# A change to a kernel

A Trainium2 kernel in raw Bass. Each change is traced through the code before it is run; then its result is given, and at the end why.

## The inputs

From the reference program:

~~~python
D_MODEL = 1024
BATCH = 1
SEQ = 256
DEPTH = 2
CHUNK = 64
N_MIXERS = 2
D_FF = 2816
PLE_DIM = 256
S5_GROUP = 16
S5_GROUPS = D_MODEL // S5_GROUP
S5_STATE = 64
SB_HEAD_DIM = 64
SB_HEADS = D_MODEL // SB_HEAD_DIM
Q_BLOCK = 128
N_A = (DEPTH + 1) // 2
N_B = DEPTH // 2
EPS = 1e-6
DT_MIN = 1e-3
DT_MAX = 1e-1
kernel_name = 'hybrid_s5_stickbreaking_macaron'
_drawn_inputs = setup_inputs
def setup_inputs(seed: int = 0) -> dict:
    key = jax.random.key(seed)
    ks = jax.random.split(key, 32)
    f32 = jnp.float32
    nrm = lambda k, shape, s: jax.random.normal(k, shape, f32) * s
    gain = lambda k, shape: 1.0 + 0.02 * jax.random.normal(k, shape, f32)
    d_in = D_MODEL ** -0.5
    a_im0 = math.pi * jnp.arange(S5_STATE, dtype=f32)
    return {
        'x': jax.random.normal(ks[0], (BATCH, SEQ, D_MODEL), f32),
        'p': jax.random.normal(ks[1], (DEPTH, BATCH, SEQ, PLE_DIM), f32),
        'ffn1_norm': gain(ks[2], (DEPTH, D_MODEL)),
        'ffn1_w1': nrm(ks[3], (DEPTH, D_MODEL, D_FF), d_in),
        'ffn1_w3': nrm(ks[4], (DEPTH, D_MODEL, D_FF), d_in),
        'ffn1_w2': nrm(ks[5], (DEPTH, D_FF, D_MODEL), D_FF ** -0.5),
        'mix_norm': gain(ks[6], (DEPTH, D_MODEL)),
        'ffn2_norm': gain(ks[7], (DEPTH, D_MODEL)),
        'ffn2_w1': nrm(ks[8], (DEPTH, D_MODEL, D_FF), d_in),
        'ffn2_w3': nrm(ks[9], (DEPTH, D_MODEL, D_FF), d_in),
        'ffn2_w2': nrm(ks[10], (DEPTH, D_FF, D_MODEL), D_FF ** -0.5),
        'ple_norm': gain(ks[11], (DEPTH, D_MODEL)),
        'ple_proj': nrm(ks[12], (DEPTH, PLE_DIM, D_MODEL), PLE_DIM ** -0.5),
        'ple_gate': nrm(ks[13], (DEPTH, D_MODEL, D_MODEL), d_in),
        's5_w_in': nrm(ks[14], (N_A, D_MODEL, D_MODEL), d_in),
        's5_a_re': -0.5 + 0.01 * jax.random.normal(ks[15], (N_A, S5_GROUPS, S5_STATE), f32),
        's5_a_im': a_im0 + 0.01 * jax.random.normal(ks[16], (N_A, S5_GROUPS, S5_STATE), f32),
        's5_log_dt': jax.random.uniform(ks[17], (N_A, S5_GROUPS), f32,
                                        math.log(DT_MIN), math.log(DT_MAX)),
        's5_b_re': nrm(ks[18], (N_A, S5_GROUPS, S5_STATE, S5_GROUP), (2 * S5_GROUP) ** -0.5),
        's5_b_im': nrm(ks[19], (N_A, S5_GROUPS, S5_STATE, S5_GROUP), (2 * S5_GROUP) ** -0.5),
        's5_c_re': nrm(ks[20], (N_A, S5_GROUPS, S5_GROUP, S5_STATE), S5_STATE ** -0.5),
        's5_c_im': nrm(ks[21], (N_A, S5_GROUPS, S5_GROUP, S5_STATE), S5_STATE ** -0.5),
        's5_d': jax.random.normal(ks[22], (N_A, D_MODEL), f32),
        's5_w_glu': nrm(ks[23], (N_A, D_MODEL, 2 * D_MODEL), d_in),
        'sb_w_qkv': nrm(ks[24], (N_B, D_MODEL, 3 * D_MODEL), d_in),
        'sb_w_o': nrm(ks[25], (N_B, D_MODEL, D_MODEL), d_in),
        'final_norm': gain(ks[26], (D_MODEL,)),
    }
def setup_inputs(seed=0):
    import zlib
    import numpy as np
    out = dict(_drawn_inputs(seed))
    spreads = {}
    factors = {'ffn1_norm': 5.244,
     'mix_norm': 12.838,
     'ffn2_norm': 6.251,
     'ple_norm': 64.0,
     's5_a_re': 64.0,
     's5_b_re': 3.119,
     's5_b_im': 3.188,
     's5_c_re': 3.149,
     's5_c_im': 3.158,
     'final_norm': 7.837}
    for name, (base, spread) in spreads.items():
        noise = np.random.default_rng([zlib.crc32(name.encode()), seed]).standard_normal(out[name].shape)
        drawn = base * np.exp(spread * noise) if base else spread * noise
        out[name] = __import__('jax').numpy.asarray(drawn.astype(out[name].dtype))
    for name, factor in factors.items():
        out[name] = (out[name] * factor).astype(out[name].dtype)
    return out
~~~

## The kernel

This version passes the check below. Parts that the changes do not touch are left out, as marked.

~~~python
from contextlib import ExitStack
import concourse.bass as bass
from concourse import mybir
F32 = mybir.dt.float32
F32R = mybir.dt.float32r
BF16 = mybir.dt.bfloat16
ALU = mybir.AluOpType
ACT = mybir.ActivationFunctionType
P = 128
EPS = 1e-6
HALF = [0, 0, 1, 0, 1, 0, 1, 0, 1, 0]
TURN = 6.28125, 0.0019354820251464844, -1.7484556e-07
# ... lines 13 to 17 left out
        self.n0 = first_chunk
        self.u = operand
        self.f = ffn
        self.e = gates
        self.q = ples
CHUNKS = {"ffn1": 66, "ffn2": 66, "s5": 24, "attn": 32, "ple": 10, "final": 0}
SETS = {"ffn1": 1, "ffn2": 1, "s5": 2, "attn": 2, "ple": 1, "final": 0}
KINDS = [("ffn1", 0), ("s5", 0), ("ffn2", 0), ("ple", 0), ("ffn1", 1), ("attn", 1), ("ffn2", 1), ("ple", 1), ("final", 1)]
FFN_IN_TWO = 68
def plan(kinds):
    stages, n, u, f, e, q = [], 0, 0, 0, 0, 0
    for index, (kind, layer) in enumerate(kinds):
        stages.append(Stage(kind, layer, index, n, u, f, e, q))
        e, q = e + 4 * (kind in ("s5", "ple")), q + (kind == "ple")
        n, u, f = n + CHUNKS[kind], u + SETS[kind], f + (kind[:3] == "ffn")
        if kind[:3] == "ffn" and index:
            n += FFN_IN_TWO - CHUNKS[kind]
    return stages, n
def hybrid_trunk(nc, x, p, ffn1_norm, ffn1_w1, ffn1_w3, ffn1_w2, mix_norm, ffn2_norm, ffn2_w1, ffn2_w3, ffn2_w2,
                 ple_norm, ple_proj, ple_gate, s5_w_in, s5_a_re, s5_a_im, s5_log_dt, s5_b_re, s5_b_im,
                 s5_c_re, s5_c_im, s5_d, s5_w_glu, sb_w_qkv, sb_w_o, final_norm, out, kinds=KINDS):
    _, T, D = x.shape
    DFF = ffn1_w1.shape[2]
    KD = D // P
# ... lines 42 to 48 stand in the diff
    MASKED = -1e30
    H, S = s5_b_re.shape[3], s5_b_re.shape[2]
    NQ = D // (2 * H)
    TAU, NC = 4, T // 4
    QG = 8
    STEPS = NH + 2
    DEPTH = 3
    norms = [ffn1_norm, mix_norm, ffn2_norm, ple_norm]
    norm_of = {"ffn1": 0, "s5": 1, "attn": 1, "ffn2": 2, "ple": 3}
    ffn_weights = {"ffn1": (ffn1_w1, ffn1_w3, ffn1_w2), "ffn2": (ffn2_w1, ffn2_w3, ffn2_w2)}
    with ExitStack() as ctx:
        top = [-(-nc.sbuf_base // 32) * 32]
        spot = {}
        def sb(name, shape, dt=F32, at=None):
            size = 2 if dt == BF16 else 4
            for d in shape[1:]:
                size *= d
            if at is None:
                at = top[0]
                top[0] += -(-size // 32) * 32
            spot[name] = at
            return nc.alloc_sbuf_tensor_at(name, shape, dt, offset=at)
        def sem(name):
# ... lines 72 to 78 stand in the diff
        squares = sb("squares", [P, 2, 2, T])
        square_sum = sb("square_sum", [P, 2, T])
        mean_sq = sb("mean_sq", [P, TB])
        r_col = sb("r_col", [P, TB])
        minus_half = sb("minus_half", [P, TB])
        r_diag = sb("r_diag", [P, TB, P])
        r_row = sb("r_row", [P, T])
        gain_rows = sb("gain_rows", [9 * KD, P])
        gain = sb("gain", [P, 9 * KD])
        a_n = sb("a_n", [P, 2, T])
        b_n = sb("b_n", [P, 2, T])
        silu = sb("silu", [P, 2, T])
        prod = sb("prod", [P, 2, T])
        g_hi = sb("g_hi", [P, 2, 2, T], F32R)
        g_lo = sb("g_lo", [P, 2, 2, T], F32R)
        rows_in = sb("rows_in", [P, TB, D], at=spot["g_hi"])
        p_rows = sb("p_rows", [P, TB, T])
        s5_rows = sb("s5_rows", [NQ, 4, P])
        skip = sb("skip", [P, NQ // 4, 2 * H], at=spot["p_rows"])
        p_hi = sb("p_hi", [P, 2, T], F32R)
        p_lo = sb("p_lo", [P, 2, T], F32R)
# ... lines 100 to 106 left out
        half_1 = spot["op_both"] + 2 * KD * T * 4, spot["op_both"] + 3 * KD * T * 4
# ... lines 108 to 110 left out
        z_ops = sb("z_ops", [P, 2, NB, 4, T], F32R, at=spot["w_in_state"])
# ... lines 112 to 114 left out
        dense = sb("dense", [P, 2, 2, NQ * H], at=spot["turn"])
        within = [sb(f"within{i}", [P, NQ // 2, P], at=half_1[1 - i]) for i in range(2)]
        x_scaled = sb("x_scaled", [P, KD, T], at=half_1[0])
        u_steps = sb("u_steps", [P, NQ, NC], at=spot["g_hi"])
        b_in = sb("b_in", [P, 2, NQ, H], at=half_1[0])
        c_in = sb("c_in", [P, 2, NQ, H], at=half_1[0] + 2 * NQ * H * 4)
        c_rows = sb("c_rows", [P, KD, 2, S], at=half_1[1])
        tmp = sb("tmp", [P, 2, NQ * 32], at=spot["decay"])
        small = sb("small", [P, 32, NQ], at=spot["p_hi"])
        scratch = sb("scratch", [P, 2, 512], at=spot["p_hi"])
        dt_rows = sb("dt_rows", [NQ, 2])
        g_all = sb("g_all", [P, 2 * NG, 2, T], F32R, at=mixer)
        low_part = sb("low_part", [P, 2, 2, T], at=mixer + 16 * NG * T)
        kT = sb("kT", [P, KD, T], at=mixer)
        qT = sb("qT", [P, KD, T], at=mixer + 4 * KD * T)
        val = sb("val", [P, TB, D], at=mixer + 8 * KD * T)
        HW = T + P
        z_abs, z_exp, z_log, drop, att = (sb(name, [P, DEPTH, HW], at=mixer + 12 * KD * T + 4 * DEPTH * HW * i)
                                           for i, name in enumerate(("z_abs", "z_exp", "z_log", "drop", "att")))
        drop_both = sb("drop_both", [P, DEPTH, 2, HW], F32R, at=mixer + 12 * KD * T + 20 * DEPTH * HW)
# ... lines 135 to 137 left out
        bank = [ctx.enter_context(nc.psum_tensor(f"bank{b}", [P, 2, T], F32)) for b in range(2)]
        stat = ctx.enter_context(nc.psum_tensor("stat", [P, 512], F32))
        misc = ctx.enter_context(nc.psum_tensor("misc", [P, 512], F32))
        raw_landed = [sem(f"raw_landed{s}") for s in range(RING)]
        hi_done, lo_done, pe_done = sem("hi_done"), sem("lo_done"), sem("pe_done")
# ... lines 143 to 196 left out
        silu_done, prod_done = sem("silu_done"), sem("prod_done")
        g_hi_done, g_lo_done = sem("g_hi_done"), sem("g_lo_done")
# ... lines 199 to 205 left out
        def a_chunk(w, half, col):
            return w[half * 512:(half + 1) * 512, col].rearrange("(k p) c -> p k c", p=P)
        def slot_a(buf, n):
            return buf[:, n % RING, :].rearrange("p (k c) -> p k c", k=4)
        GATE, OUT = 0, 1
        GLU = [(w, j, half) for half in range(2) for j in range(NB) for w in (GATE, OUT) if (w, j) != (OUT, NB - 1)] + \
              [(OUT, NB - 1, half) for half in range(2)]
        glu_bank = [[bank[0], bank[1], acc[2], stat], [acc[0], acc[1], acc[3], misc]]
# ... lines 214 to 237 left out
        def peeled(nxt):
            return 3 if nxt.kind == "s5" else 1
        HALVES_AT = [(2, 5), (3, 2), (3, 6), (4, 4), (5, 2), (5, 6), (6, 4), (7, 2)]
        def block_at(c):
            i = c - (CHUNKS["ffn1"] - 4 - NQ // 2 + 1)
            return i if 0 <= i < NQ // 2 else None
        def block_rows(b, c):
            return within[b].rearrange("p (i c) x -> p i c x", c=4)[:, :, c, :]
        def operand(u, k):
            if u in z_set:
                return [z_ops[:, i, k // 2, k % 2, :] for i in range(2)]
            return op_hi[:, HALF[u], k, :], op_lo[:, HALF[u], k, :]
        OUT_ORDER = [(j, half) for half in range(2) for j in range(NB)]
        out_bank = [bank[0], bank[1], stat.rearrange("p (k t) -> p k t", k=2), misc.rearrange("p (k t) -> p k t", k=2)]
        ple_bank = [acc[2], acc[0], acc[1], acc[2]]
        last_bank = [acc[2][:, 0, :], bank[0][:, 0, :]]
        proj_bank = [bank[0], bank[1], misc.rearrange("p (k t) -> p k t", k=2), acc[3]]
        val_bank = [[t.rearrange("p a t -> p (a t)") for t in pair] for pair in ((bank[0], bank[1]), (acc[2], acc[3]))]
        z_bank = [misc] + [acc[b].rearrange("p a t -> p (a t)") for b in (0, 1, 3)]
        Z_BANKS = len(z_bank)
        o_bank = acc[2][:, 0, :]
        block = ctx.enter_context(nc.Block())
# ... lines 260 to 267 stand in the diff
                sp.dma_start(dst, src).then_inc(raw_landed[slot], 16)
            def load_s5_parameters():
                sp.dma_start(s5_rows[:, 0, :], s5_a_re[0].rearrange("(q e) p -> q (e p)", e=2)).then_inc(s5_landed, 16)
                sp.dma_start(s5_rows[:, 1, :], s5_a_im[0].rearrange("(q e) p -> q (e p)", e=2)).then_inc(s5_landed, 16)
                sp.dma_start(dt_rows[:, :], s5_log_dt[0].rearrange("(q e) -> q e", e=2)).then_inc(s5_landed, 16)
                sp.dma_start(s5_rows[0:KD, 3, :], s5_d[0].rearrange("(k c) -> k c", k=KD)).then_inc(s5_landed, 16)
                for i, c in enumerate((s5_c_re, s5_c_im)):
                    sp.dma_start(c_rows[:, :, i], c[0].rearrange("(k g) h p -> (g h) k p", k=KD)).then_inc(c_landed, 16)
            def load_b(i):
                src = (s5_b_re, s5_b_im)[i][0].rearrange("(q e) p h -> (e p) q h", e=2)
                sp.dma_start(b_in[:, i], src).then_inc(b_landed, 16)
            def load_ffn(st):
# ... lines 280 to 289 stand in the diff
                    load_s5_parameters()
                load(st.n0 + 3, (st.n0 + 3) % RING, a_chunk(w3, 1, slice(0, 256)), True)
                load_b(0)
                load(st.n0 + 4, (st.n0 + 4) % RING, a_chunk(w1, 0, slice(256, 512)), True)
                load_b(1)
# ... lines 295 to 301 stand in the diff
                    down(n + 4, s + 4, g - 1)
                down(st.n0 + 6 * NG - 2, st.n0 + 6 * NG - 2, NG - 1)
            def load_ffn_in_two(st):
                w1, w3, w2 = (w[st.layer] for w in ffn_weights[st.kind])
                n = st.n0
                for g in range(NG):
                    for w in (w1, w3):
                        load_group(n, w, 256 * g)
                        n += 2
                for j in range(NB):
                    for c in range(6):
                        src = w2[512 * c:min(512 * c + 512, DFF), 256 * j:256 * j + 256].rearrange("(k p) c -> p k c", p=P)
                        load(n, n % RING, src, True)
                        n += 1
            def load_group(n, w, col):
                for half in range(2):
                    load(n + half, (n + half) % RING, a_chunk(w, half, slice(col, col + 256)), True)
            def load_ple(st):
                for kt in range(2):
                    load(st.n0 + kt, (st.n0 + kt) % RING, ple_proj[st.layer, kt * P:(kt + 1) * P, :], False)
                for j in range(NB):
                    load_group(st.n0 + 2 + 2 * j, ple_gate[st.layer], 256 * j)
            def load_s5(st):
                for j in range(NB):
                    load_group(st.n0 + 2 * j, s5_w_in[0], 256 * j)
                for i, (which, j, half) in enumerate(GLU):
                    n, col = st.n0 + 8 + i, (D if which == GATE else 0) + 256 * j
                    load(n, n % RING, a_chunk(s5_w_glu[0], half, slice(col, col + 256)), True)
            def load_attn(st):
                w = sb_w_qkv[0]
                for i in range(8):
                    n, half, kk = st.n0 + i, i // 4, i % 4
                    src = w[256 * kk:256 * kk + 256, 2 * D + 512 * half:2 * D + 512 * half + 512]
                    load(n, n % RING, src.rearrange("(k p) c -> p k c", p=P), True)
# ... lines 336 to 338 left out
                for i, (j, half) in enumerate(OUT_ORDER):
                    n = st.n0 + 24 + i
                    load(n, n % RING, a_chunk(sb_w_o[0], half, slice(256 * j, 256 * j + 256)), True)
            for tb in range(TB):
                sp.dma_start(rows_in[:, tb, :], x[0, tb * P:(tb + 1) * P, :]).then_inc(rows_landed, 16)
            for st, nxt in zip(stages, stages[1:] + [None]):
                if nxt is not None and nxt.kind == "ple":
                    if any(o.kind == "s5" for o in stages):
                        sp.wait_ge(block_skip, 2)
                    if nxt.q:
                        sp.wait_ge(p_turned, nxt.q)
                    sp.dma_start(p_rows[:, :, :],
# ... lines 351 to 359 left out
                if st.kind == "final":
                    for tb in range(TB):
                        for half in range(2):
                            cols = slice(half * D // 2, (half + 1) * D // 2)
                            for i in range(2):
                                sp.wait_ge(out_rows[i], 2 * tb + half + 1)
                            sp.dma_start(out[0, tb * P:(tb + 1) * P, cols], rows_in[:, tb, cols]).then_inc(stored, 16)
                    sp.wait_ge(stored, 16 * 2 * TB)
# ... lines 368 to 518 left out
                        times_itself(new, cur)
                    cur, new, n = new, cur, 2 * n
                ts(decay[:, :, :], over(sm(mag), NC), 1.0, 0.0)
                pool.memset(decay[:, :, 0:1], 0.0).then_inc(turns_ready, 1)
            link(pool.memset(w_in_state[:, :, :, :, :, :], 0.0))
            tt(sm(31), ident[:, 0:32], ident[:, 32:64], ALU.add)
            tt(sm(31), sm(31), ident[:, 64:96], ALU.add)
            tt(sm(31), sm(31), ident[:, 96:128], ALU.add)
            for i in range(2):
                pool.memset(w_state_out[:, 0, 16 * i:16 * i + 16], 0.0).then_inc(state_zeroed, 1)
            for st in stages:
                norm(st.v)
                if st.v == 0 and any(o.kind == "s5" for o in stages):
                    s5_parameters()
                if st.kind == "attn":
                    attention()
        @block.scalar
        def _(act):
            for i, src in enumerate(norms):
                act.dma_start(gain_rows[2 * i * KD:2 * (i + 1) * KD, :], src.rearrange("l (k p) -> (l k) p", p=P))\
                    .then_inc(gains_landed if i else first_gain_landed, 16)
            act.dma_start(gain_rows[8 * KD:9 * KD, :], final_norm.rearrange("(k p) -> k p", p=P))\
# ... lines 541 to 547 stand in the diff
                if n < n_chunks:
                    split_hi(n, n % RING, n // RING + 1, width)
            def high_parts(v, u, b):
                act.wait_ge(x_new, 4 * v + b + 1)
                for k in (2 * b, 2 * b + 1):
                    act.activation(op_hi[:, HALF[u], k, :], xT[:, k, :], ACT.Copy,
                                   scale=gain_col(stages[v], k)).then_inc(op_hi_done, 1)
            def square(v, b):
                act.wait_ge(x_new, 4 * v + b + 1)
                if b >= 2 or v > 0:
                    act.wait_ge(squares_used, 4 * v + 2 * (b >= 2))
                act.activation(squares[:, b % 2], xT[:, 2 * b:2 * b + 2, :], ACT.Square).then_inc(squared, 1)
            def prep(v, u, banks=range(NB)):
                for b in banks:
                    if u is not None:
                        high_parts(v, u, b)
                    square(v, b)
            def ffn(st, nxt):
                n0, base = st.n0, NG * st.f
                def do_silu(g):
                    act.wait_ge(a_taken, base + g + 1)
                    if st.f or not isinstance(g, int) or g:
                        act.wait_ge(prod_done, base + g)
# ... lines 571 to 576 stand in the diff
                split(n0 + 4)
                c_take(0)
                split(n0 + 5)
# ... lines 580 to 589 stand in the diff
                            place_halves(HALVES_AT.index((g, j)))
                        if (g, j) == (2, 3):
                            zero_state(0)
                        if (g, j) == (2, 6):
                            zero_state(1)
                        if (g, j) == (4, 2):
                            first_state()
                def group(g):
                    n = g * 6 + (n0 - 2)
                    part(n, 2, g)
                    do_g_hi(g - 1, 0)
                    part(n, 3, g)
                    part(n, 4, g)
                    if nxt.kind == "s5" and isinstance(g, int) and g == 1:
                        c_take(1)
                    part(n, 5, g)
                    do_silu(g)
                    part(n, 6, g)
                    if not isinstance(g, int) or g < NG - 1:
                        part(n, 7, g)
                if nxt.kind == "s5":
# ... lines 611 to 617 stand in the diff
                n = n0 + 6 * (NG - 1) - 2
                do_g_hi(NG - 1, 1)
                part(n, 7, NG - 1)
                split(n + 8)
                prep(nxt.v, nxt.u if nxt.kind != "final" else None, [0, 1])
                split(n + 9)
                prep(nxt.v, nxt.u if nxt.kind != "final" else None, [2, 3])
            def ffn_in_two(st, nxt):
                n0, base = st.n0, NG * st.f
                def copy_low(h, n):
                    act.wait_ge(pe_done, n)
                    act.activation(low_part[:, h], pairs[h][:, :, 1, :], ACT.Copy).then_inc(low_copied, 1)
                for g in range(NG):
                    n = n0 + 4 * g
                    split(n + 3)
                    copy_low(0, n + 2)
                    if g == 0:
                        split(n + 4)
                        split(n + 5)
                    act.wait_ge(a_normed, NG * (st.f - 1) + g + 1)
                    act.activation(silu[:, :, :], a_n[:, :, :], ACT.Silu).then_inc(silu_done, 1)
# ... lines 639 to 710 left out
            def first_state():
                act.wait_ge(state_zeroed, 4)
                act.wait_ge(c_ready, 2)
                for e in range(2):
                    r = slice(64 * e, 64 * e + 64)
                    for part in range(2):
                        act.activation(w_state_out[r, part, :, 0, e, :], c_in[r, part], ACT.Copy).then_inc(state_first, 1)
            def place_halves(i):
                act.wait_ge(dense_ready, 2 * i + 2)
                for e in range(2):
                    r = slice(64 * e, 64 * e + 64)
# ... lines 722 to 731 left out
            def s5_blocks(c):
# ... lines 733 to 738 left out
                for quad in (2, 3):
                    r = slice(32 * quad, 32 * quad + 32)
# ... lines 741 to 749 left out
            def s5(st, nxt):
                n0, zu = st.n0, st.u + 1
                def place(j):
                    act.wait_ge(u_turned, j + 1)
                    act.activation(u_steps[:, 8 * j:8 * j + 8, :].rearrange("p q c -> p (q c)"),
                                   bank[j % 2].rearrange("p a t -> p (a t)"), ACT.Copy).then_inc(u_placed, 1)
# ... lines 756 to 765 left out
                for i in range(24):
# ... lines 767 to 771 left out
                    if i >= 8:
                        which, j, half = GLU[i - 8]
                        if half and which == GATE:
                            act.wait_ge(pe_done, n0 + i + 1)
# ... lines 776 to 783 left out
            def attention(st, nxt):
                n0, o_set = st.n0, st.u + 1
                split(n0 + 3)
                for half in range(2):
# ... lines 788 to 790 left out
                    act.wait_ge(pe_done, n0 + 4 * half + 4)
# ... lines 792 to 878 left out
        def _(dve):
            def split_lo(n, slot, width=1024):
                dve.wait_ge(hi_done, n + 1)
                dve.tensor_tensor(w_lo[:, slot, 0:width], raw[:, slot, 0:width], w_hi[:, slot, 0:width].bitcast(F32),
                                  ALU.subtract).then_inc(lo_done, 1)
            def split(n, width=1024):
                if n < n_chunks:
                    split_lo(n, n % RING, width)
# ... lines 887 to 957 left out
            def ffn(st, nxt):
                n0, base, v = st.n0, NG * st.f, st.v
                def take_a(n, g):
                    dve.wait_ge(pe_done, n + 1)
                    if st.f or not isinstance(g, int) or g:
                        dve.wait_ge(silu_done, base + g)
                    dve.tensor_tensor(a_n[:, :, :], bank[0][:, :, :], r_bc, ALU.mult).then_inc(a_taken, 1)
                def take_b(n, g):
                    dve.wait_ge(pe_done, n + 1)
                    dve.tensor_tensor(b_n[:, :, :], bank[1][:, :, :], r_bc, ALU.mult).then_inc(b_taken, 1)
                    dve.wait_ge(silu_done, base + g + 1)
                    dve.wait_ge(b_taken, base + g + 1)
                    if st.f or not isinstance(g, int) or g:
                        dve.wait_ge(g_hi_done, base + g)
                    dve.tensor_tensor(prod[:, :, :], silu[:, :, :], b_n[:, :, :], ALU.mult).then_inc(prod_done, 1)
                def do_g_lo(g, half):
                    dve.wait_ge(g_hi_done, base + g + 1)
                    dve.tensor_tensor(g_lo[:, half], prod[:, :, :], g_hi[:, half].bitcast(F32), ALU.subtract)\
                        .then_inc(g_lo_done, 1)
                split(n0 + 3)
                stat_mean(v)
                split(n0 + 4)
                stat_diag(v)
                s5_angles()
                stat_row(v)
                dve.wait_ge(r_row_ready, v + 1)
                take_a(n0 + 1, 0)
                s5_squares()
                s5_inverse()
# ... lines 987 to 993 stand in the diff
                    n = g * 6 + (n0 - 2)
                    part(n, 2)
                    do_g_lo(g - 1, 0)
                    part(n, 3)
                    part(n, 4)
                    take_a(n + 1, g)
                    part(n, 5)
                    if isinstance(g, int) and g == NG - 1:
                        take_b(n + 3, g)
                        part(n, 6)
                    else:
# ... lines 1005 to 1011 stand in the diff
                n = n0 + 6 * (NG - 1) - 2
                do_g_lo(NG - 1, 1)
                part(n, 7)
                split(n + 8)
                residual_from_acc(nxt.v, nxt.u if nxt.kind != "final" else None, st.f, n + 9)
            def ffn_in_two(st, nxt):
                n0, base, v = st.n0, NG * st.f, st.v
                normed, summed = NG * (st.f - 1), NB * (st.f - 1)
                copied = (2 * NG + NB) * (st.f - 1)
                def sum_a(g):
                    dve.wait_ge(pe_done, n0 + 4 * g + 2)
                    dve.wait_ge(low_copied, copied + 2 * g + 1)
                    dve.wait_ge(silu_done, base + g)
                    dve.tensor_tensor(a_n[:, :, :], pairs[0][:, :, 0, :], low_part[:, 0], ALU.add).then_inc(a_taken, 1)
                def norm_a(g):
                    dve.wait_ge(a_taken, base + g + 1)
                    dve.tensor_tensor(a_n[:, :, :], a_n[:, :, :], r_bc, ALU.mult).then_inc(a_normed, 1)
                def take_b(g):
                    dve.wait_ge(pe_done, n0 + 4 * g + 4)
                    dve.wait_ge(low_copied, copied + 2 * g + 2)
                    dve.tensor_tensor(b_n[:, :, :], pairs[1][:, :, 0, :], low_part[:, 1], ALU.add).then_inc(b_taken, 1)
# ... lines 1033 to 1040 left out
                def residual(j):
                    y, xj = pairs[j % 2], xT[:, 2 * j:2 * j + 2, :]
                    dve.wait_ge(pe_done, n0 + 50 + 6 * j)
                    dve.wait_ge(low_copied, copied + 2 * NG + j + 1)
# ... lines 1045 to 1051 left out
                for g in range(NG):
# ... lines 1053 to 1086 left out
            def ple(st, nxt):
# ... lines 1088 to 1096 left out
                for j in range(NB - 1 if nxt.kind == "final" else NB):
                    dve.wait_ge(pe_done, n0 + 4 + 2 * j)
# ... lines 1099 to 1164 left out
            def s5(st, nxt):
                n0, zu, v, u = st.n0, st.u + 1, nxt.v, nxt.u
                def place(j):
                    dve.wait_ge(pe_done, n0 + 2 * j + 2)
# ... lines 1169 to 1171 left out
                    dve.tensor_tensor(by_step, bank[j % 2].rearrange("p k (c t) -> p k c t", t=TAU),
# ... lines 1173 to 1229 left out
                for i in range(24):
# ... lines 1231 to 1235 left out
                    if i >= 8:
                        which, j, half = GLU[i - 8]
                        if half and which == OUT:
                            dve.wait_ge(pe_done, n0 + i + 1)
# ... lines 1240 to 1250 left out
            def attention(st, nxt):
                n0, o_set = st.n0, st.u + 1
                def take_kq(j, which):
                    dve.wait_ge(pe_done, n0 + 10 + 4 * j + 2 * which)
                    dst = (kT, qT)[which][:, 2 * j:2 * j + 2, :]
                    if which:
                        op = dve.scalar_tensor_tensor(out=dst, in0=bank[1][:, :, :], scalar=SCALE, in1=r_bc,
                                                      op0=ALU.mult, op1=ALU.mult)
                    else:
                        op = dve.tensor_tensor(dst, bank[0][:, :, :], r_bc, ALU.mult)
# ... lines 1261 to 1316 left out
                for j in range(NB):
                    dve.wait_ge(pe_done, n0 + 29 + j)
# ... lines 1319 to 1356 left out
        def _(pe):
            def products(o, wh, wl, xh, xl, start, stop):
                pe.matmul(o, wh, xh, start=start, stop=False, skip_group_check=True)
                pe.matmul(o, wl, xh, start=False, stop=False, skip_group_check=True)
                return pe.matmul(o, wh, xl, start=False, stop=stop, skip_group_check=True)
# ... lines 1362 to 1377 left out
            def chunk_a(n, slot, half, o, u, ready=True, hooks={}, kks=range(4)):
                pe.wait_ge(lo_done, n + 1)
                for kk in kks:
                    k = 4 * half + kk
                    if not ready:
                        pe.wait_ge(op_lo_done, KD * u + k + 1)
                    for m in range(2):
                        wh, wl = (w[:, slot, (kk * 2 + m) * P:(kk * 2 + m + 1) * P] for w in (w_hi, w_lo))
                        mm = products(o[:, m, :], wh, wl, *operand(u, k), k == 0 and m == 0, k == KD - 1)
                    if kk == 3:
                        mm.then_inc(pe_done, 1)
                    if k in hooks:
                        hooks[k]()
# ... lines 1391 to 1394 left out
            def group(n, o, u, **kw):
                for half in range(2):
                    chunk_a(n + half, (n + half) % RING, half, o, u, **kw)
            def ple(st, nxt):
                n0, u = st.n0, st.u
                pe.wait_ge(p_lo_done, st.q + 1)
                for early in (True, False):
                    for kt in range(2):
                        if early:
                            pe.wait_ge(lo_done, n0 + kt + 1)
                        else:
                            pe.wait_ge(x_new, 4 * st.v + 4)
                        for m in range(KD - 2) if early else (KD - 2, KD - 1):
                            wh, wl = (w[:, (n0 + kt) % RING, m * P:(m + 1) * P] for w in (w_hi, w_lo))
                            mm = products(proj_bank[m // 2][:, m % 2, :], wh, wl, p_hi[:, kt, :], p_lo[:, kt, :],
                                          kt == 0 and m % 2 == 0, kt == 1)
                        if not early:
                            mm.then_inc(pe_done, 1)
# ... lines 1413 to 1420 left out
                def tile(half, m, kk):
                    n, k = n0 + 8 + half, 4 * half + kk
                    wh, wl = (w[:, n % RING, (kk * 2 + m) * P:(kk * 2 + m + 1) * P] for w in (w_hi, w_lo))
                    return products(last_bank[m], wh, wl, *operand(u, k), k == 0, k == KD - 1)
                pe.wait_ge(lo_done, n0 + 9)
# ... lines 1426 to 1428 left out
                mm.then_inc(pe_done, 1)
                pe.wait_ge(lo_done, n0 + 10)
# ... lines 1431 to 1473 left out
            def s5(st):
# ... lines 1475 to 1518 left out
                def spread(j):
                    pe.wait_ge(u_scaled, j + 1)
                    su = scratch[:, 1, :].rearrange("p (k t c) -> p k t c", k=2, t=TAU)
                    o = bank[j % 2].rearrange("p a t -> p (a t)").rearrange("p (k j c) -> p k j c", k=2, c=NC)
# ... lines 1523 to 1528 left out
                def turn(g):
# ... lines 1530 to 1532 left out
                    for k in range(2):
                        for tau in range(TAU):
                            for h in range(2):
                                r = slice(NC * h, NC * h + NC)
# ... lines 1537 to 1540 left out
                def between(i, k):
                    for kind, *which in BETWEEN.get((i, k), []):
                        work[kind](*which)
                def at(i):
# ... lines 1545 to 1551 left out
                for i in range(24):
                    n = n0 + i
                    if i < 8:
                        if i >= 4 and i % 2 == 0:
                            pe.wait_ge(u_placed, i // 2 - 1)
                        chunk_a(n, n % RING, i % 2, bank[i // 2 % 2], u, ready=i >= 2,
                                hooks=at(i))
                    else:
                        which, j, half = GLU[i - 8]
                        if which == GATE and j < 2 and half == 0:
                            pe.wait_ge(u_placed, 3 + j)
                        if (which, j) in ((OUT, 1), (GATE, 2)) and half == 0:
                            pe.wait_ge(x_back, 4)
                        pe.wait_ge(op_lo_done, KD * (u + 1) + 4 * (half + 1))
                        o = glu_bank[which][j]
                        if j == NB - 1:
                            o = o.rearrange("p (k t) -> p k t", k=2)
                        chunk_a(n, n % RING, half, o, u + 1, hooks=at(i))
# ... lines 1570 to 1594 left out
            def scores(j):
# ... lines 1596 to 1598 left out
                for first in (True, False):
                    for h in (2 * j, 2 * j + 1):
                        zb, rows = z_bank[h % Z_BANKS], slice(DH * (h % 2), DH * (h % 2) + DH)
# ... lines 1602 to 1614 left out
            def attention(st):
                n0, u = st.n0, st.u
                o_set[0] = u + 1
                for i in range(8):
                    n, half = n0 + i, i // 4
                    pe.wait_ge(lo_done, n + 1)
                    for kk in range(2):
# ... lines 1622 to 1624 left out
                        wh, wl = (w[:, n % RING, kk * 512:(kk + 1) * 512] for w in (w_hi, w_lo))
                        for tb in range(TB):
                            xh, xl = (o[:, HALF[u], k, tb * P:(tb + 1) * P] for o in (op_hi, op_lo))
                            o = val_bank[half][tb]
                            pe.matmul(o, xh, wh, start=k == 0, stop=False)
                            pe.matmul(o, xh, wl, start=False, stop=False)
                            mm = pe.matmul(o, xl, wh, start=False, stop=k == KD - 1)
                        if kk == 1:
                            mm.then_inc(pe_done, 1)
# ... lines 1634 to 1638 left out
                group(n0 + 8, bank[0], u)
                group(n0 + 10, bank[1], u)
                def out_part(c, kks, **kw):
                    j, half = OUT_ORDER[c]
                    n = n0 + 24 + c
                    chunk_a(n, n % RING, half, out_bank[j], u + 1, ready=False, kks=kks, **kw)
                for s in range(STEPS):
                    if s < 12:
# ... lines 1647 to 1649 left out
                        chunk_a(n, n % RING, s % 2, bank[s // 2 % 2], u, hooks={4 * (s % 2) + 1: lambda: middle(s)})
# ... lines 1651 to 1669 left out
            def wide(h, m, wh, wl, x, first, last):
                pe.matmul(pairs[h][:, m].rearrange("p i t -> p (i t)"), wh, x.rearrange("p i t -> p (i t)"), start=first,
                          stop=False, skip_group_check=True)
                return pe.matmul(pairs[h][:, m, 0, :], wl, x[:, 0, :], start=False, stop=last, skip_group_check=True)
            def ffn_in_two(st, nxt):
                n0, base, v, u = st.n0, NG * st.f, st.v, st.u
                def up(n, h, half, ready=True, hooks={}):
                    slot = n % RING
                    pe.wait_ge(lo_done, n + 1)
                    for kk in range(4):
# ... lines 1680 to 1682 left out
                        for m in range(2):
                            cols = slice((kk * 2 + m) * P, (kk * 2 + m + 1) * P)
                            mm = wide(h, m, w_hi[:, slot, cols], w_lo[:, slot, cols], op_both[:, HALF[u], k], k == 0, k == KD - 1)
                        if kk == 3:
                            mm.then_inc(pe_done, 1)
# ... lines 1688 to 1690 left out
                for g in range(NG):
# ... lines 1692 to 1709 left out
                for j in range(NB):
                    h = j % 2
                    if j < 2:
                        pe.wait_ge((a_taken, b_taken)[h], base + NG)
                    else:
                        pe.wait_ge(down_summed, 2 * (NB * (st.f - 1) + j - 2) + 1)
                    for c in range(6):
                        n = n0 + 44 + 6 * j + c
                        pe.wait_ge(lo_done, n + 1)
                        kks = range(4 if c < 5 else 2)
                        for kk in kks:
                            f = 4 * c + kk
                            if j == 0 and f % 2 == 0:
                                pe.wait_ge(g_lo_done, base + f // 2 + 1)
                            for m in range(2):
                                cols = slice((kk * 2 + m) * P, (kk * 2 + m + 1) * P)
                                mm = wide(h, m, w_hi[:, n % RING, cols], w_lo[:, n % RING, cols], g_all[:, f], f == 0,
                                          f == 2 * NG - 1)
                        mm.then_inc(pe_done, 1)
            def turn_p(q):
                pe.wait_ge(p_landed, 16 * (q + 1))
                pe.wait_ge(gain_ready, 2)
                for kt in range(2):
                    for tb in range(TB):
                        mm = pe.transpose(misc[:, kt * T + tb * P:kt * T + (tb + 1) * P],
                                          p_rows[:, tb, kt * P:(kt + 1) * P], ident[:, :])
                mm.then_inc(p_turned, 1)
            def ffn(st, nxt):
# ... lines 1738 to 1747 stand in the diff
                        s5_blocks(n - n0)
                def down(n, s, half):
# ... lines 1750 to 1756 stand in the diff
                    pe.wait_ge(x_new, 4 * v)
                    if st.q:
                        pe.wait_ge(gate_taken, 4 * st.q - 3)
                if st.e:
                    pe.wait_ge(gate_ready, st.e - 3)
                up(n0, n0, 0, ready=False, hooks={7: s5_turn} if nxt.kind == "s5" else {})
                pe.wait_ge(x_new, 4 * v + 4)
                if nxt.kind == "ple":
                    pe.wait_ge(p_landed, 16 * (nxt.q + 1))
                    pe.wait_ge(gain_ready, 2)
                    for kt in range(2):
                        for tb in range(TB):
                            mm = pe.transpose(misc[:, kt * T + tb * P:kt * T + (tb + 1) * P],
                                              p_rows[:, tb, kt * P:(kt + 1) * P], ident[:, :])
                    mm.then_inc(p_turned, 1)
                if st.f:
                    pe.wait_ge(b_taken, base)
                if st.e:
                    pe.wait_ge(gate_ready, st.e - 2)
                    if st.q:
                        pe.wait_ge(gate_taken, 4 * st.q)
                up(n0 + 2, n0 + 2, 1, hooks={2: lambda: stat_sum(v), 6: lambda: stat_spread(v)})
                def whole(g, first=False):
                    n, s = g * 6 + (n0 - 2), n0 + 4
                    pe.wait_ge(a_taken, g + base)
                    up(n, s, 0)
                    pe.wait_ge(b_taken, g + base)
                    up(n + 2, s + 2, 1)
                    if first:
                        pe.wait_ge(c_ready, 2)
                        open_acc()
# ... lines 1788 to 1794 stand in the diff
                n = n0 + 6 * (NG - 1) - 2
                pe.wait_ge(g_lo_done, base + NG)
                pe.wait_ge(lo_done, n + 8)
                for m in range(KD):
                    for j in range(2):
                        mm = down_tile(n + 6, m, j, 1)
                    if m % 2:
                        mm.then_inc(acc_done, 1)
                pe.matmul(bank[0][:, 0, 0:2], zeros_b[:, :], zeros_b[:, 0:2], start=True, stop=True).then_inc(pe_done, 2)
            pe.wait_ge(consts_ready, 5)
            def keep_warm(n):
                for _ in range(n):
                    pe.matmul(stat[:, 0:P], zeros_b[:, :], zeros_b[:, :], start=True, stop=True)
            keep_warm(43)
            pe.wait_ge(rows_landed, 16 * TB)
            def turn_gains(R):
                pe.transpose(misc[:, 0:R], gain_rows[0:R, :], ident[0:R, 0:R]).then_inc(gain_turned, 1)
            for k in range(KD):
                if k == 4:
                    pe.wait_ge(first_gain_landed, 16)
                    turn_gains(2 * KD)
                for tb in range(TB):
# ... lines 1817 to 1880 left out
~~~

## The check

Each version is built for the chip and then run in the instruction-level simulator with its race detector on. The run must end, and the outputs must be finite and agree with the reference within bounds. A version can fail by a data race, a semaphore race, a deadlock, NaN or inf, wrong values, a read of memory that it has not written, or a refusal by the build. The simulator fills memory that was never written with NaN and refuses most reads of bytes that still belong to an earlier tile.

## Change 1, to the kernel above

~~~diff
--- before.py
+++ after.py
@@ -42,7 +42,7 @@
     TB = T // P
     NG = DFF // 256
     NB = KD // 2
-    RING = 3
+    RING = 4
     stages, n_chunks = plan(kinds)
     NH, DH = 16, 64
     SCALE = DH ** -0.5
@@ -72,7 +72,7 @@
             return ctx.enter_context(nc.semaphore(name))
         raw = sb("raw", [P, RING, 1024])
         w_hi = sb("w_hi", [P, RING, 1024], F32R)
-        w_lo = sb("w_lo", [P, RING, 1024], F32R)
+        w_lo = sb("w_lo", [P, RING, 1024], F32R, at=spot["raw"])
         xT = sb("xT", [P, KD, T])
         op_both = sb("op_both", [P, 2, KD, 2, T], F32R)
         op_hi, op_lo = op_both[:, :, :, 0, :], op_both[:, :, :, 1, :]
@@ -260,8 +260,8 @@
         @block.sync
         def _(sp):
             def load(n, slot, src, shape_k):
-                if not isinstance(n, int) or n >= RING:
-                    sp.wait_ge(lo_done, n - (RING - 1))
+                if n >= RING:
+                    sp.wait_ge(pe_done, n - (RING - 1))
                 dst = raw[:, slot, :]
                 if shape_k:
                     dst = raw[:, slot, 0:src.shape[1] * src.shape[2]].rearrange("p (k c) -> p k c", k=src.shape[1])
@@ -280,10 +280,10 @@
                 w1, w3, w2 = (w[st.layer] for w in ffn_weights[st.kind])
                 def pair(w, n, s, g):
                     for half in range(2):
-                        load(n + half, (s + half) % RING, a_chunk(w, half, bass.ds(g * 256, 256)), True)
+                        load(n + half, (n + half) % RING, a_chunk(w, half, slice(g * 256, g * 256 + 256)), True)
                 def down(n, s, g):
                     for j in range(2):
-                        load(n + j, (s + j) % RING, w2[bass.ds(g * 256 + j * P, P), :], False)
+                        load(n + j, (n + j) % RING, w2[g * 256 + j * P:g * 256 + j * P + P, :], False)
                 pair(w1, st.n0, st.n0, 0)
                 load(st.n0 + 2, (st.n0 + 2) % RING, a_chunk(w3, 0, slice(0, 256)), True)
                 if st.v == 0:
@@ -295,7 +295,7 @@
                 load(st.n0 + 5, (st.n0 + 5) % RING, a_chunk(w1, 1, slice(256, 512)), True)
                 pair(w3, st.n0 + 6, st.n0 + 6, 1)
                 down(st.n0 + 8, st.n0 + 8, 0)
-                with sp.Fori(2, NG) as g:
+                for g in range(2, NG):
                     n, s = g * 6 + (st.n0 - 2), st.n0 + 4
                     pair(w1, n, s, g)
                     pair(w3, n + 2, s + 2, g)
@@ -541,7 +541,7 @@
                 .then_inc(gains_landed, 16)
             def split_hi(n, slot, uses, width=1024):
                 act.wait_ge(raw_landed[slot], uses * 16)
-                if not isinstance(n, int) or n >= RING:
+                if n >= RING:
                     act.wait_ge(pe_done, n - (RING - 1))
                 act.activation(w_hi[:, slot, 0:width], raw[:, slot, 0:width], ACT.Copy).then_inc(hi_done, 1)
             def split(n, width=1024):
@@ -571,6 +571,8 @@
                     act.activation(silu[:, :, :], a_n[:, :, :], ACT.Silu).then_inc(silu_done, 1)
                 def do_g_hi(g, half):
                     act.wait_ge(prod_done, base + g + 1)
+                    if g:
+                        act.wait_ge(pe_done, n0 + 6 * g + 4)
                     act.activation(g_hi[:, half], prod[:, :, :], ACT.Copy).then_inc(g_hi_done, 1)
                 split(n0 + 3)
                 s5_take()
@@ -580,10 +582,9 @@
                 s5_phasors()
                 do_silu(0)
                 def part(n, j, g):
-                    m = n0 + j - 2
                     if nxt.kind == "s5" and isinstance(n, int):
                         take_turned(n + j - 3 - n0)
-                    split_hi(n + j, m % RING, g * 2 + (m // RING + 1))
+                    split(n + j)
                     if nxt.kind == "s5" and isinstance(n, int):
                         s5_blocks(n + j - 3 - n0)
                         if (g, j) in HALVES_AT:
@@ -611,7 +612,7 @@
                     for g in range(1, NG - peeled(nxt)):
                         group(g)
                 else:
-                    with act.Fori(1, NG - peeled(nxt)) as g:
+                    for g in range(1, NG - peeled(nxt)):
                         group(g)
                 for g in range(NG - peeled(nxt), NG):
                     group(g)
@@ -987,7 +988,7 @@
                 split(n0 + 5)
                 take_b(n0 + 3, 0)
                 def part(n, j):
-                    split_lo(n + j, (n0 + j - 2) % RING)
+                    split(n + j)
                     if nxt.kind == "s5" and isinstance(n, int):
                         s5_blocks(n + j - 3 - n0)
                 def group(g):
@@ -1005,7 +1006,7 @@
                         part(n, 6)
                         take_b(n + 3, g)
                         part(n, 7)
-                with dve.Fori(1, NG - peeled(nxt)) as g:
+                for g in range(1, NG - peeled(nxt)):
                     group(g)
                 for g in range(NG - peeled(nxt), NG):
                     group(g)
@@ -1738,10 +1739,10 @@
                 n0, base, v, u = st.n0, NG * st.f, st.v, st.u
                 def up(n, s, which, **kw):
                     for half in range(2):
-                        chunk_a(n + half, (s + half) % RING, half, bank[which], u, **kw)
+                        chunk_a(n + half, (n + half) % RING, half, bank[which], u, **kw)
                         behind(n + half)
-                def down_tile(s, m, j, half):
-                    wh, wl = (w[:, (s + j) % RING, m * P:(m + 1) * P] for w in (w_hi, w_lo))
+                def down_tile(n, m, j, half):
+                    wh, wl = (w[:, (n + j) % RING, m * P:(m + 1) * P] for w in (w_hi, w_lo))
                     return products(acc[m // 2][:, m % 2, :], wh, wl, g_hi[:, half, j, :], g_lo[:, half, j, :], False, False)
                 def behind(n):
                     if nxt.kind == "s5" and isinstance(n, int):
@@ -1750,7 +1751,7 @@
                     for j in range(2):
                         pe.wait_ge(lo_done, n + j + 1)
                         for m in range(KD):
-                            mm = down_tile(s, m, j, half)
+                            mm = down_tile(n, m, j, half)
                         mm.then_inc(pe_done, 1)
                         behind(n + j)
                 if st.v:
@@ -1788,7 +1789,7 @@
                     pe.wait_ge(g_lo_done, g + base)
                     down(n + 4, s + 4, 0)
                 whole(1, True)
-                with pe.Fori(2, NG - peeled(nxt)) as g:
+                for g in range(2, NG - peeled(nxt)):
                     whole(g)
                 for g in range(NG - peeled(nxt), NG):
                     whole(g)
~~~

### Trace

1. Hunks in order.
 - `RING` goes 3 to 4.
 - `w_lo` is placed at `spot["raw"]`, so both names own the same bytes.
 - `load` waits `pe_done >= n-3` instead of `lo_done >= n-2`.
 - `load_ffn` takes slots from `n`, with Python slices and a Python loop.
 - `split_hi` waits `pe_done >= n-3`.
 - `do_g_hi` gains `if g: act.wait_ge(pe_done, n0 + 6 * g + 4)`.
 - `part` on the scalar and vector engines calls `split(n + j)`.
 - The remaining `Fori` loops become Python loops.
 - `up`, `down` and `down_tile` on the PE take slots from `n`.

2. Space. Before, three buffers of 3 x 4096 B made 36864 B per partition. After, `raw` and `w_hi` of 4 x 4096 B make 32768 B. It shrinks; `w_lo` still has 4-byte elements and the same shape as `raw`, so its offset is aligned.

3. Is the subtraction legal in place? `w_lo[:, slot] = raw[:, slot] - w_hi[:, slot]` has equal start and equal step for input and output. The skill's VectorE page gives `tensor_tensor` only 1x and 2x_1P, and fp32 runs at 1x; the split-in-halves hazard belongs to the 2-port modes, which this op lacks. Each element is read before its own result lands. All inputs are in SBUF at partition 0. Legal.

4. Does the scalar engine read `raw` before the vector engine overwrites it? `split_lo` begins with `dve.wait_ge(hi_done, n + 1)`, and that increment sits on the ACTIVATE that reads `raw`, so it marks completion. Closed.

5. Does a DMA overwrite a low part that the PE still reads? Chunk 4 goes to slot 0 and waits `pe_done >= 1`, the last matmul of chunk 0. Chunk 40 waits 37, which is chunk 36 done. The PE counts in chunk order, and the final dummy matmul adds 2 for chunks 64 and 65. Thus chunk 66 waits 63, 67 waits 64, and 68 waits 65, met only by that +2. In `ple` both first chunks increment in the second pass, kt 0 then 1, again in order. PE reads follow `lo_done`, which follows the scalar read, so every user of the slot is covered.

6. Landing counts. `split` passes `n // RING + 1` uses: chunk 5 waits `raw_landed[1] >= 32`. The load of chunk 9 into slot 1 waits `pe_done >= 6`, after chunk 5 was used, so two DMAs on one slot semaphore never overlap. No intermediate count can satisfy a wait.

7. Slots in the unrolled FFN. For g=2, n = n0+10: loads use (n0+10)%4, splits use the same function of n, and `up` uses `(n + half) % RING`. `down(n+4, ...)` uses n0+14 and n0+15. For g=10, n = n0+58; the tail calls `down_tile(n + 6, ...)`, chunks 64 and 65, matching SP's `down(st.n0 + 6*NG - 2, ...)` = 64. The leftover `s` arguments are unused. Consistent.

8. Does the later DMA wait make a cycle? The earlier `split_hi` needed `pe_done >= n-2`; load and split now need only n-3, so the split chain is looser. What remains is SP work queued behind a load. At the first stage the parameters follow load 2, load 3 has no wait, `load_b(0)` follows, load 4 needs one consumed chunk, then `load_b(1)`. PE chunks 0 and 1 increment before the `7: s5_turn` hook, so `s5_turn` cannot hold up load 4 or 5. `p_rows` is issued before its FFN's chunks and needs only earlier loads. No cycle in the printed lines.

9. `load_b(0)` used to sit behind `lo_done >= 1` and now sits behind nothing. `b_in` lies at `half_1[0]`, the second half of `op_both`. At start only `HALF[0] = 0` is in use among the operand halves, and the printed aliases on `b_in`'s own bytes are later users. No earlier access appears.

10. What did the stronger split wait protect? In `group(g)`, `part(n, 2, g)` splits chunk 6g, formerly after `pe_done >= 6g-2`, now 6g-3. Right after it, `do_g_hi(g-1, 0)` overwrites `g_hi[:, 0]`, read by down of g-2 (chunks 6g-4 and 6g-3, finished at 6g-2). The added wait with argument g-1 is n0+6(g-1)+4 = n0+6g-2, exactly that. For g=2 it is 10: chunks 8 and 9 done. `do_g_lo` waits `g_hi_done`, so `g_lo` inherits it. With argument 0 there is no earlier reader among down products, and `rows_in`, the alias, is behind the `prod_done` chain.

11. Can the added wait hang? At g=2 the PE needs chunks 8 and 9 split; group 1 split up to n+7 = 11, and its `do_g_lo(0,0)` is earlier on the vector queue. At the tail, `do_g_hi(10, 1)` waits 64: chunks 62 and 63 were split by group 10, and `g_lo_done` 10 came from `do_g_lo(9, 0)`. `part(n, 7)` after it is chunk 65, not needed for 64. No hang.

12. Unrolling makes `isinstance(n, int)` true on the vector engine and PE for more groups, so `s5_blocks` is now called there. `block_at(c)` is c - (66-4-16+1) = c - 47, valid for c 47 to 62. The last formerly symbolic group is 7, n = 40: the vector argument peaks at 44 and the PE at 45. The peeled group 8 already passed 45 and 46. The bodies of `s5_blocks` are left out; the printed index selects no block for the new calls.

13. Other users of the old margin of two: `take_a`, `take_b`, `copy_low`, `sum_a`, and the GLU and attention steps print their own `pe_done` waits. `do_silu` waits `a_taken` and `prod_done`. In `ffn_in_two`, `low_part[:, 0]` is rewritten after `a_normed` of the previous group was waited for, and `g_all` has a place per group. The scalar `take_turned` and `s5_blocks` bodies are left out, so any reliance there cannot be read.

14. Weighing. The riskiest access is the DMA into bytes that are also the low weights, closed by `sp.wait_ge(pe_done, n - (RING - 1))`. The second is the `g_hi` overwrite, closed by the added wait. No fault is found in printed lines; residual risk lies in left-out scalar code that might lean on the old margin. The forecast is a pass.

Verdict before the run: it passes the check (chance of passing: 83 in 100).

### Result

The version passed the check.

## Why change 1 passed

A near version failed with a data race:

~~~text
RaceCondition: Single-core race (core 0)
WRITE(g_hi_67) without proper synchronization with prior op READ(g_hi_67) which is PE instruction #332, but this WRITE is only synchronized with PE instructions through #309.
Prior Instruction I-5744 :  PE Matmult out=[dt.float32@acc1_set+768:[[1024, 128], [1, 256]]] in=[dt.float32r@g_hi_67_set+256:[[1024, 128], [1, 256]], dt.float32r@w_lo_51_set+1920:[[4096, 128], [1, 128]]] start_tensor_calc=False stop_tensor_calc=False tile_size=(128, 128) tile_position=(0, 0) 
[cut]
~~~

From that version to this one:

~~~diff
--- before.py
+++ after.py
@@ -572,4 +572,6 @@
                 def do_g_hi(g, half):
                     act.wait_ge(prod_done, base + g + 1)
+                    if g:
+                        act.wait_ge(pe_done, n0 + 6 * g + 4)
                     act.activation(g_hi[:, half], prod[:, :, :], ACT.Copy).then_inc(g_hi_done, 1)
                 split(n0 + 3)
~~~

The riskiest place is `do_g_hi(g - 1, 0)`, which rewrites `g_hi[:, 0]` while down products may still read it. In `group(g)` it follows the split of chunk n0+6g. In the passing kernel, with `RING = 3`, that split waited for `pe_done` at n0+6g-2, meaning both down chunks of product g-2 (6g-4 and 6g-3) were finished. With `RING = 4` the same wait reaches only 6g-3, so chunk 6g-3 may still be running.

The added `act.wait_ge(pe_done, n0 + 6 * g + 4)`, called with g-1, equals n0+6g-2 and restores the order.

The near version differs only by lacking that wait and its `if g:`. Its message names a PE read of `g_hi_67_set+256` (half 0, j=1) and `w_lo_51_set+1920` (slot 1, m=7). That fits chunk 9, likely the write of `do_g_hi(1, 0)` at g=2. The last `g_hi` read in a 24-matmul chunk is its 23rd, and 309+23 = 332: synchronization ended exactly at chunk 8.

The rule comes from code and message: a write to bytes of a buffer that another engine reads needs a wait or a barrier that covers that engine's last earlier read of those bytes. Sharing `raw` and `w_lo` holds through `hi_done` and `pe_done`. A chip run: not run.

The trace in hindsight. The forecast was right. Step 10 decided it: it derived the lost count (6g-2 becoming 6g-3) and the added wait that restores it, the same one-chunk gap that the near version's message shows. Step 11's count of 64 and its chunks 62 and 63 recount correctly, as do step 5's 63, 64 and 65 and step 12's block range 47 to 62. Steps 12 and 13 rested partly on left-out bodies (`s5_blocks`, `take_turned`). The result settles, for the simulator, that these hold no lost ordering and that the shared bytes, the unrolled loops and the added wait cause no race or hang.

To carry over. When a ring gets deeper and its slot waits become looser by one, list every other buffer whose reuse leaned on the old count, and check that each write still waits for its last reader's final chunk.
